# A change to a kernel

A Trainium2 kernel in Tile. Each change is traced through the code before it is run; then its result is given, and at the end why.

## The inputs

From the reference program:

~~~python
D_MODEL = 1024
BATCH = 1
SEQ = 512
DEPTH = 2
BLOCK_Q = 128
EPS = 1e-6
NEG_INF = -1e30
ROPE_THETA = 10000.0
MLA_HEADS = 8
MLA_Q_RANK = 256
MLA_KV_RANK = 128
MLA_NOPE = 64
MLA_ROPE = 32
MLA_QK = MLA_NOPE + MLA_ROPE
MLA_V = 64
SB_HEADS = 8
SB_DIM = 64
SB_WIDTH = SB_HEADS * SB_DIM
FOX_HEADS = 16
FOX_DIM = 64
FOX_WIDTH = FOX_HEADS * FOX_DIM
D_FF = ((8 * D_MODEL // 3 + 255) // 256) * 256
EVEN_IN = MLA_Q_RANK + MLA_KV_RANK + MLA_ROPE + 3 * SB_WIDTH
EVEN_OUT = MLA_HEADS * MLA_V + SB_WIDTH
ODD_IN = 3 * FOX_WIDTH + FOX_HEADS
ODD_OUT = FOX_WIDTH
DEPTH_2 = 1
N_MEM = 256
MLSTM_HEADS = 4
MLSTM_HEAD_DIM = D_MODEL // MLSTM_HEADS
MLSTM_DIM = MLSTM_HEADS * MLSTM_HEAD_DIM
MLSTM_CHUNK = 128
CONV_WIDTH = 4
SGU_GROUPS = 8
SGU_GROUP_DIM = D_MODEL // SGU_GROUPS
SGU_DIM = SGU_GROUPS * SGU_GROUP_DIM
SGU_CHUNK = 128
N_BRANCH = 2
IN_WIDTHS = (2 * MLSTM_DIM, MLSTM_DIM, MLSTM_DIM, MLSTM_HEADS, MLSTM_HEADS, SGU_DIM, SGU_DIM, N_BRANCH * D_MODEL)
def setup_inputs(seed=0):
    out = dict(first_inputs(seed))
    for name, value in second_inputs(seed + 1).items():
        if name != "x":
            out[name + "_2"] = value
    return out
def setup_inputs(seed=0):
    import zlib
    import numpy as np
    out = dict(_drawn_inputs(seed))
    spreads = {}
    factors = {'l0_mla_q_a_norm': 3.482,
     'l0_mla_q_norm': 2.677,
     'l0_mla_k_norm': 2.927,
     'norm_mix_g_2': 4.083,
     'b_gate_2': 8.0,
     'conv_b_2': 35.214,
     'mh_norm_g_2': 8.0,
     'sgu_norm_g_2': 5.923,
     'b_s_2': 5.2,
     'norm_x_g_2': 8.0,
     'norm_mem_g_2': 8.0,
     'norm_moe_g_2': 3.078,
     'b_rg_2': 29.988,
     'b_re_2': 19.912,
     'norm_f_g_2': 7.947}
    for name, (base, spread) in spreads.items():
        noise = np.random.default_rng([zlib.crc32(name.encode()), seed]).standard_normal(out[name].shape)
        drawn = base * np.exp(spread * noise) if base else spread * noise
        out[name] = __import__('jax').numpy.asarray(drawn.astype(out[name].dtype))
    for name, factor in factors.items():
        out[name] = (out[name] * factor).astype(out[name].dtype)
    return out
~~~

## The kernel

This version passes the check below. Parts that the changes do not touch are left out, as marked.

~~~python
from contextlib import ExitStack
import concourse.bass as bass
import concourse.tile as tile
from concourse import mybir
F32 = mybir.dt.float32
F32R = mybir.dt.float32r
BF = mybir.dt.bfloat16
I32 = mybir.dt.int32
U32 = mybir.dt.uint32
AF = mybir.ActivationFunctionType
ALU = mybir.AluOpType
AX = mybir.AxisListType
PSUM = bass.MemoryType.PSUM
D = 1024
# ... lines 15 to 28 left out
class K:
    def __init__(self, ctx, tc, a, o):
# ... lines 31 to 33 left out
        self.const = e(tc.tile_pool(name="const", bufs=1))
        self.rp = e(tc.tile_pool(name="rp", bufs=1))
        self.wstack = e(ExitStack())
        self.tmp = self.wstack.enter_context(tc.tile_pool(name="tmp", bufs=2))
        self.act = self.wstack.enter_context(tc.tile_pool(name="act", bufs=1))
        self.wp = self.wstack.enter_context(tc.tile_pool(name="wp", bufs=1))
        self.ps = e(tc.tile_pool(name="ps", bufs=4, space=PSUM))
        self.pt = e(tc.tile_pool(name="pt", bufs=2, space=PSUM))
        self.pa = e(tc.tile_pool(name="pa", bufs=2, space=PSUM))
# ... lines 43 to 47 left out
        nc.vector.tensor_scalar(self.ident[:], i[:], 0.0, None, op0=ALU.is_equal)
        self.identb = c.tile([128, 128], BF, name="identb")
        nc.vector.tensor_scalar(self.identb[:], i[:], 0.0, None, op0=ALU.is_equal)
        self.mask_q = c.tile([128, 128], BF, name="mask_q")
        nc.vector.tensor_scalar(self.mask_q[:], i[:], 0.0, -1e30, op0=ALU.is_gt, op1=ALU.mult)
        self.x = c.tile([128, 4, D], F32, name="x")
    def mark(self, name):
        pass
# ... lines 56 to 59 left out
    def mm(self):
        return self.ps.tile([128, 512], F32, name="mm", tag="mm")
    def tr(self):
        return self.pt.tile([128, 512], F32, name="tr", tag="tr")
    def wload(self, src, nk, C, raws=None):
        pieces = self.wpieces(src, nk, C, raws)
        p = next(pieces)
# ... lines 67 to 70 left out
    def wraw(self, src, k0, nk, C, eng=None):
        n = min(max(1, 2048 // C), nk - k0)
        raw = self.rp.tile([128, 2048], F32, name="raw", tag="raw", bufs=2)
        (eng or self.nc.sync).dma_start(raw[:, : n * C].rearrange("p (k c) -> p k c", c=C), src[:, k0:k0 + n, :])
        return raw
    def wpieces(self, src, nk, C, raws=None):
# ... lines 77 to 79 left out
        for k0 in range(0, nk, kb):
            n = min(kb, nk - k0)
            raw = raws.pop(0) if raws else self.wraw(src, k0, nk, C)
            for s0 in range(0, n, max(1, kb // 2)):
                m = min(max(1, kb // 2), n - s0)
                hi = self.wp.tile([128, 1024], F32R, name="whi", tag="whi", bufs=4)
                lo = self.wp.tile([128, 1024], F32R, name="wlo", tag="wlo", bufs=4)
                rr = raw[:, s0 * C:(s0 + m) * C]
                nc.scalar.copy(hi[:, : m * C], rr)
                nc.vector.tensor_tensor(out=lo[:, : m * C], in0=rr, in1=hi[:, : m * C].bitcast(F32), op=ALU.subtract)
                h3 = hi[:, : m * C].rearrange("p (k c) -> p k c", c=C)
                l3 = lo[:, : m * C].rearrange("p (k c) -> p k c", c=C)
# ... lines 92 to 101 left out
    def ws(self, *args, **kw):
        for _ in self.ws_steps(*args, **kw):
            pass
    def ws_steps(self, src, nk, C, hT, evac, N=512):
        nj = C // 128
        ps = [None] * nj
        for piece in self.wload(src, nk, C):
            for j in range(nj):
                if piece[0][0] == 0:
                    ps[j] = self.mm()
                for k, hi, lo in piece:
                    bh, bl = hT(k)
                    self.mm3(ps[j][:, :N], hi[:, j * 128:(j + 1) * 128], lo[:, j * 128:(j + 1) * 128], bh, bl, k == 0, k == nk - 1)
                if piece[-1][0] == nk - 1:
                    evac(j, ps[j])
                yield
    def narrow(self, src, hT, evac):
        nc = self.nc
        raw = self.rp.tile([128, 2048], F32, name="raw", tag="raw", bufs=2)[:, :256].rearrange("p (k c) -> p k c", c=32)
        both = self.wp.tile([128, 1024], F32R, name="whi", tag="whi", bufs=4)[:, :512].rearrange("p (k c) -> p k c", c=64)
        nc.sync.dma_start(raw, src)
        nc.scalar.copy(both[:, :, :32], raw)
        nc.vector.tensor_tensor(out=both[:, :, 32:], in0=raw, in1=both[:, :, :32].bitcast(F32), op=ALU.subtract)
        ps = self.mm()
        for k in range(8):
            for n in range(2):
                nc.tensor.matmul(ps[:64, :], both[:, k, :], hT(k)[n], start=k + n == 0, stop=k + n == 8)
        part = self.tmp.tile([128, D], F32, name="xn", tag="xn")[:64, :512]
        nc.scalar.copy(part, ps[:64, :])
        sel = self.tmp.tile([64, 36], F32, name="sel_n", tag="sel_n", bufs=1)
        nc.vector.tensor_reduce(out=sel[:, :32], in_=self.ident[:64, :64].rearrange("p (j f) -> p f j", f=32), op=ALU.add, axis=AX.X)
        nc.vector.tensor_copy(sel[:, 32:], sel[:, 4:8])
        ps = self.mm()
        nc.tensor.matmul(ps[:36, :], sel[:], part, start=True, stop=True)
        evac(0, ps)
    def ts(self, *args, **kw):
        for _ in self.ts_steps(*args, **kw):
            pass
    def ts_steps(self, src, nk, C, hT, evac, nt=4, first=False, last=False, whole=False, fine=False, bank=None, raws=None):
        ps = [None] * nt
        n = -(-nk // 2)
# ... lines 143 to 149 left out
        pieces = self.wload(src, nk, C, raws)
        for size in sizes:
            group = [kk for _ in range(size) for kk in next(pieces)]
            for t in range(nt):
                if group[0][0] == 0:
                    ps[t] = (bank or self.mm)()
                for k, hi, lo in group:
                    ah, al = hT(k)
                    sl = slice(t * 128, (t + 1) * 128)
                    self.mm3(ps[t][:, :C], ah[:, sl], al[:, sl], hi, lo, k == 0, k == nk - 1)
                    if (whole or fine) and k % 2 and k != group[-1][0]:
                        yield
                if group[-1][0] == nk - 1:
                    evac(t, ps[t])
                yield
    def rstd(self, out, ss, n, act=False):
        nc = self.nc
        w = ss.shape[-1]
        P = ss.shape[0]
        v = self.tmp.tile([128, 8], F32, name="rs_v", tag="rs_v")[:P, :w]
        r = self.tmp.tile([128, 8], F32, name="rs_r", tag="rs_r")[:P, :w]
        q = self.tmp.tile([128, 8], F32, name="rs_q", tag="rs_q")[:P, :w]
        tt = nc.vector.tensor_tensor
        nc.vector.tensor_scalar(v, ss, 1.0 / n, EPS, op0=ALU.mult, op1=ALU.add)
# ... lines 174 to 178 left out
        for i in range(1 if act else 3):
            if w == 1:
                nc.vector.scalar_tensor_tensor(q, r, v, r, op0=ALU.mult, op1=ALU.mult)
            else:
                tt(out=q, in0=r, in1=r, op=ALU.mult)
                tt(out=q, in0=q, in1=v, op=ALU.mult)
            nc.vector.tensor_scalar(q, q, -0.5, 1.5, op0=ALU.mult, op1=ALU.add)
            tt(out=out if act or i == 2 else r, in0=r, in1=q, op=ALU.mult)
    def bcast(self, src, n, name, pool=None, tag=None, eng=None, bufs=1):
        t = (pool or self.tmp).tile([128, n], F32, name=name, tag=tag or name, bufs=bufs)
        (eng or self.nc.gpsimd).dma_start(t[:], bass.AP(tensor=src.tensor, offset=src.offset, ap=[[0, 128], [1, n]]))
        return t
    def norm_tile(self, src, gb, n=D, act=True):
        nc = self.nc
        xn = self.tmp.tile([128, D], F32, name="xn", tag="xn")[:, :n]
        ss = self.tmp.tile([128, 1], F32, name="ss", tag="ss", bufs=4)
        nc.scalar.activation(xn, src, AF.Square, accum_out=ss[:])
        rs = self.tmp.tile([128, 1], F32, name="rs", tag="rs", bufs=4)
        self.rstd(rs[:], ss[:], n, act)
        nc.vector.scalar_tensor_tensor(xn, src, rs[:], gb, op0=ALU.mult, op1=ALU.mult)
        return xn
    def split_out(self, ps, hi, lo):
        self.nc.scalar.copy(hi, ps)
        self.nc.vector.tensor_tensor(out=lo, in0=ps, in1=hi.bitcast(F32), op=ALU.subtract)
    def to_T(self, src, nk, hi, lo, t):
        nc = self.nc
        for k0 in range(0, nk, 4):
            m = min(4, nk - k0)
            pt = self.tr()
            for k in range(m):
# ... lines 209 to 220 stand in the diff
        with self.tc.high_priority(offset=500):
            for t in range(4):
                xn[t] = self.norm_tile(self.x[:, t, :], gb[:])
                if not pinned:
                    self.to_T(xn[t], 8, hi, lo, t)
                elif t > 0:
                    self.to_T(xn[t - 1], 8, hi, lo, t - 1)
            if pinned:
                self.to_T(xn[3], 8, hi, lo, 3)
        self.nc = nc
        return lambda k: (hi[:, k], lo[:, k])
    def ffn(self, g, wgu, wdn):
        nc = self.nc
        gb = self.bcast(g, D, "gb")
        with self.tc.tile_pool(name="ff", bufs=1) as fp:
            def pair():
                return (fp.tile([128, 512], F32R, name="fhi", tag="fhi", bufs=13),
                        fp.tile([128, 512], F32R, name="flo", tag="flo", bufs=13))
            w0 = []
            for k0 in (0, 4):
                raw = self.rp.tile([128, 2048], F32, name="raw", tag="raw", bufs=2)
                nc.sync.dma_start(raw[:].rearrange("p (k c) -> p k c", c=512), wgu[0][:, k0:k0 + 4, :])
                for k in range(4):
# ... lines 244 to 250 stand in the diff
                    pg = {}
                    def evac(j, ps):
                        if j < 2:
                            sg = fp.tile([128, 512], F32, name="sg", tag="sg", bufs=3)
                            nc.scalar.activation(sg[:], ps[:], AF.Silu)
                            pg[j] = sg
                            return
                        sg = pg[j - 2]
                        hi, lo = pair()
                        nc.vector.tensor_tensor(out=sg[:], in0=sg[:], in1=ps[:], op=ALU.mult)
                        nc.scalar.copy(hi[:], sg[:])
                        nc.vector.tensor_tensor(out=lo[:], in0=sg[:], in1=hi[:].bitcast(F32), op=ALU.subtract)
                        hs.append((hi, lo))
                    if b == 0:
                        ps = [self.mm() for _ in range(4)]
                        for t in range(2):
                            sl = slice(t * 256, (t + 1) * 256)
                            for j in range(4):
                                js = slice(j * 128, (j + 1) * 128)
                                for k in range(8):
                                    bh, bl = hT(k)
                                    self.mm3(ps[j][:, sl], w0[k][0][:, js], w0[k][1][:, js], bh[:, sl], bl[:, sl], k == 0, k == 7)
                                if t == 1:
                                    evac(j, ps[j])
                    else:
                        self.ws(wgu[b], 8, 512, hT, evac)
                nk = 2 * (b1 - b0)
                for half in range(2):
                    def evac2(t, ps):
                        xs = self.x[:, t, half * 512:(half + 1) * 512]
                        nc.vector.tensor_tensor(out=xs, in0=xs, in1=ps[:], op=ALU.add)
                    self.ts(wdn[half][:, 2 * b0:2 * b1, :], nk, 512, lambda k: (hs[k][0][:], hs[k][1][:]), evac2, last=b0 > 0 and half == 1)
    def copy(self, i, out, src, scale=None):
        if i % 2:
            if scale is None:
                self.nc.vector.tensor_copy(out, src)
            else:
                self.nc.vector.tensor_scalar(out, src, scale, None, op0=ALU.mult)
        else:
            if scale is None:
                self.nc.scalar.copy(out, src)
            else:
                self.nc.scalar.mul(out, src, scale)
    def attn_steps(self, pool, pairs):
        nc = self.nc
        po = {}
        def logits(s):
# ... lines 298 to 301 left out
            for h in range(2):
# ... lines 303 to 309 left out
                nc.scalar.activation(p[:, :n], ps[:, :n], AF.Exp, bias=nm[:], accum_out=l[:])
# ... lines 311 to 314 left out
        def turn(s, ps):
            i = s % 4
            out = []
            for h, p in enumerate(ps):
# ... lines 319 to 323 left out
                self.copy(i + h, pT[:, :n], pt[:, :n])
                out.append(pT)
            return out
        def values(s, pTs):
            v, ohi, olo = pairs[s // 4][3:]
            i = s % 4
            if i == 0:
                po[s // 4] = self.mm()
# ... lines 332 to 347 left out
    def sb_head(self, pool, q, k, v, po):
        nc = self.nc
        sps = {}
        for kb in (3, 2, 1, 0):
            n = 512 - kb * 128
            z = self.mm()
# ... lines 354 to 373 left out
            else:
                xn = self.tmp.tile([128, 2, 512], F32R, name="xn", tag="xn")
                sph, spl = xn[:, 0], xn[:, 1]
                nc.vector.tensor_copy(sph[:, :n], sp[:, :n])
                nc.vector.tensor_tensor(out=spl[:, :n], in0=sp[:, :n], in1=sph[:, :n].bitcast(F32), op=ALU.subtract)
# ... lines 379 to 412 left out
    def rope(self, pool, x, t, H):
        nc = self.nc
        g = nc.gpsimd
        c = self.cos[:, t:t + 1, :].to_broadcast([128, H, 16])
        s = self.sin[:, t:t + 1, :].to_broadcast([128, H, 16])
        r1, r2 = x[:, :, 64:80], x[:, :, 80:96]
        m = [pool.tile([128, H, 16], F32, name=f"rp{i}", tag=f"rp{i}", bufs=2) for i in range(4)]
# ... lines 420 to 423 left out
        g.tensor_tensor(out=r1, in0=m[0][:], in1=m[1][:], op=ALU.subtract)
        g.tensor_tensor(out=r2, in0=m[2][:], in1=m[3][:], op=ALU.add)
    def heads_T(self, src, H, w, dst, t, scale=None):
        nc = self.nc
        for h0 in range(0, H, 4):
# ... lines 429 to 432 left out
            self.copy(t, dst[:w, h0:h0 + m, t * 128:(t + 1) * 128], pt[:w, : m * 128].rearrange("p (h c) -> p h c", c=128), scale)
# ... lines 434 to 436 left out
    def even_(self):
        nc, a, tc = self.nc, self.a, self.tc
        ex = tc.tile_pool
# ... lines 440 to 445 left out
        for t in range(4):
            sync.dma_start(self.x[:, t, :], x3[:, t, :])
            if t == 0:
                gb = self.bcast(a["l0_attn_norm"], D, "gb", eng=sync)
# ... lines 450 to 452 left out
        hT = self.norm_T(gb, True)
# ... lines 454 to 465 left out
        with ex(name="e_act", bufs=1) as ea:
# ... lines 467 to 472 left out
            with ex(name="e_pre", bufs=1) as ep:
# ... lines 474 to 484 left out
                self.mark("e.A")
                def ev_a(t, ps):
                    pj = ep.tile([128, 416], F32, name="pj", tag="pj", bufs=2)
                    nc.scalar.copy(pj[:], ps[:, :416])
# ... lines 489 to 491 left out
                    nc.scalar.activation(scr[:], pj[:, 384:], AF.Square, accum_out=krs[:, t:t + 1])
                    nc.vector.tensor_tensor(out=krr[:, t, 64:], in0=pj[:, 384:], in1=kg[:, 64:], op=ALU.mult)
                    self.rope(ep, krr[:, t:t + 1, :], t, 1)
                self.ts(a["w_a"], 8, 416, hT, ev_a, first=True, raws=raws)
                self.mark("e.MLAprep")
# ... lines 497 to 503 left out
                for g in range(2):
                    def ev_uq(t, ps):
                        x = ep.tile([128, 4, 96], F32, name="qtm", tag="qtm", bufs=4)
                        sc = ep.tile([128, 4, 96], F32, name="qsc", tag="qsc", bufs=2)
                        ss = ep.tile([128, 4], F32, name="ss4", tag="ss4", bufs=2)
# ... lines 509 to 518 left out
                    def ev_kv(t, ps):
                        x = ep.tile([128, 4, 96], F32, name="ktm", tag="qtm", bufs=4)
                        sc = ep.tile([128, 4, 96], F32, name="ksc", tag="qsc", bufs=2)
                        ss = ep.tile([128, 4], F32, name="ss4", tag="ss4", bufs=2)
# ... lines 523 to 552 left out
            with ex(name="e_at", bufs=1) as ep:
# ... lines 554 to 558 left out
                steps = self.attn_steps(ep, pairs)
                fill = rest
                for pr in range(4):
# ... lines 562 to 575 left out
                    for h in range(2):
                        hh = 2 * pr + h
# ... lines 578 to 586 left out
    def odd(self):
        nc, a, tc = self.nc, self.a, self.tc
        self.table("natural_log_exp_and_others")
        hT = self.norm_T(self.bcast(a["l1_attn_norm"], D, "gb"))
        with tc.tile_pool(name="o_act", bufs=1) as oa:
# ... lines 592 to 611 left out
            with tc.tile_pool(name="o_f", bufs=1) as of:
# ... lines 613 to 636 left out
            with tc.tile_pool(name="o_at", bufs=1) as ep:
                qk = {}
                def proj(b):
                    for n in "qk":
                        qk[n, b] = ep.tile([128, 4, 512], F32, name="f" + n, tag="f" + n, bufs=2)
                    def ev(t, ps):
                        x = tm[t % 2]
                        ss = ep.tile([128, 8], F32, name="ss8", tag="ss8", bufs=2)
# ... lines 645 to 649 left out
                        hs = slice(b * 4, b * 4 + 4)
# ... lines 651 to 683 left out
    def mixer(self):
        nc, a, tc = self.nc, self.a, self.tc
        g = nc.gpsimd
        tt = nc.vector.tensor_tensor
        stt = nc.vector.scalar_tensor_tensor
        self.table("natural_log_exp_and_others")
        hT = self.norm_T(self.bcast(a["m_norm_mix"], D, "gb"))
        with tc.tile_pool(name="m_act", bufs=1) as ma:
# ... lines 692 to 695 left out
            C = ma.tile([128, 4, 2, 257], F32, name="C", tag="C")
# ... lines 697 to 699 left out
            cb = ma.tile([128, 16], F32, name="cb")
# ... lines 701 to 711 left out
            with tc.tile_pool(name="m_if", bufs=1) as mi:
# ... lines 713 to 724 left out
                sel = mi.tile([4, 4], F32, name="sel")
# ... lines 726 to 773 left out
            with mw as mp:
                def conv(dst, blk):
                    def ev(j, ps):
                        T = blk * 4 + j
# ... lines 778 to 791 left out
                for c in range(4):
                    num = mp.tile([128, 4, 257], F32, name="num", tag="num", bufs=1)
                    ss = mp.tile([128, 4], F32, name="mss", tag="mss", bufs=2)
                    for h in range(4):
# ... lines 796 to 798 left out
                        E = mp.tile([128, 128], F32, name="E", tag="E", bufs=3)
# ... lines 800 to 829 left out
                    r = mp.tile([128, 4], F32, name="mr", tag="mr", bufs=2)
# ... lines 831 to 849 left out
                self.mark("m.sv")
                for blk in range(2):
# ... lines 852 to 854 left out
                    self.ts(a["m_w_sv"][blk], 8, 512, hT, ev_sv)
                self.mark("m.sgu")
                sgg = self.bcast(a["m_sgu_norm"], D, "gb")
                for t in range(4):
                    xs = vb[:, t, :]
                    sc = self.tmp.tile([128, D], F32, name="xn", tag="xn")
                    s1 = mp.tile([128, 1], F32, name="sgs", tag="sgs", bufs=2)
                    s2 = mp.tile([128, 1], F32, name="sgr", tag="sgr", bufs=2)
                    nc.scalar.activation(sc[:], xs, AF.Square, scale=0.5, accum_out=s1[:])
                    self.rstd(s2[:], s1[:], D)
                    nc.vector.tensor_scalar(s2[:], s2[:], 0.5, None, op0=ALU.mult)
                    stt(xs, xs, s2[:], sgg[:], op0=ALU.mult, op1=ALU.mult)
# ... lines 867 to 873 left out
                g.tensor_tensor(out=wsT[:], in0=wsT[:], in1=mk[:, None, :].to_broadcast([128, 8, 128]), op=ALU.mult)
# ... lines 875 to 879 left out
                self.mark("m.u")
                for blk in range(2):
# ... lines 882 to 887 left out
                    self.ts(a["m_w_u"][blk], 8, 512, hT, ev_u)
                def gate(w, dst, bias, after=None):
                    for blk in range(2):
                        if bias is not None:
                            gb = self.bcast(bias[blk * 512:(blk + 1) * 512], 512, *(("gb2", mp) if blk else ("gb",)))
                        def ev(t, ps):
# ... lines 894 to 896 left out
                            else:
                                tt(out=th[:], in0=ps[:], in1=gb[:], op=ALU.add)
                                nc.scalar.activation(th[:], th[:], AF.Tanh, scale=0.5)
                            d = dst(t)[:, blk * 512:(blk + 1) * 512]
                            stt(d, th[:], 1.0, d, op0=ALU.add, op1=ALU.mult)
                            if after:
                                after(blk, t)
                        self.ts(w[blk], 8, 512, hT, ev, last=after is not None)
                ya = lambda t: qT[:, t].rearrange("p a b -> p (a b)")
                self.mark("m.gates")
# ... lines 907 to 909 left out
                for blk, old in enumerate(("kT", "va")):
                    yT[blk] = ma.tile([128, 2, 4, 512], F32R, name=f"yT{blk}", tag=old)
# ... lines 912 to 916 left out
            self.cross_mem(ma.tile([128, 2, D], F32, name="mem", tag="C"))
            self.out_proj(a["m_w_out"], *[[yT[k // 4][:, i, k % 4] for k in range(8)] for i in range(2)])
    def cross_mem(self, mem):
# ... lines 920 to 922 left out
        xm = self.xstack.enter_context(self.tc.tile_pool(name="x_mem", bufs=1, side="right"))
# ... lines 924 to 926 left out
        gm = self.bcast(a["x_norm_mem"], D, "gb2", xm)
# ... lines 928 to 930 left out
    def cross(self, n1, n2, n3):
        nc, a, tc = self.nc, self.a, self.tc
        tt = nc.vector.tensor_tensor
        with tc.tile_pool(name="x_act", bufs=1) as xa:
            kT = xa.tile([128, 8, 256], F32, name="xkT")
            v = xa.tile([128, 2, D], F32, name="xv")
            qT = xa.tile([128, 8, 512], F32, name="xqT")
            mT = self.mT
            for b in range(2):
                self.ws(a["x_w_k"][b], 8, 512, mT, lambda j, ps: self.copy(j, kT[:, 4 * b + j, :], ps[:, :256]), N=256)
            for b in range(2):
                self.ts(a["x_w_v"][b], 8, 512, mT, lambda t, ps: self.copy(t, v[:, t, b * 512:(b + 1) * 512], ps[:]), nt=2)
            self.xstack.close()
            self.pieces, self.rings, self.next_piece = [], [], 0
            self.order = [(p, r) for p in range(16) for r in range(12)]
            self.total = n1 + n2 + n3
            self.n3 = n3 - 2
            self.ring(n1, "ring1", side="right")
            self.mark("x.q")
            hT = self.norm_T(self.bcast(a["x_norm_x"], D, "gb"))
            for b in range(2):
                self.ws(a["x_w_q"][b], 8, 512, hT, lambda j, ps: self.copy(j, qT[:, 4 * b + j, :], ps[:]))
            ohi, olo = self.new_T()
            self.mark("x.attn")
            def logits(s):
# ... lines 956 to 962 left out
                p = xa.tile([128, 256], F32, name="xp", tag="xp", bufs=5)
                l = xa.tile([128, 1], F32, name="xl", tag="xl", bufs=4)
                nc.scalar.activation(p[:], ps[:, :256], AF.Exp, bias=nm[:], scale=0.0625, accum_out=l[:])
# ... lines 966 to 968 left out
            def values(s, p):
                h, i = s // 4, s % 4
                if i == 0:
                    po[h] = [self.mm(), self.mm()]
# ... lines 973 to 975 left out
                pT = xa.tile([128, 256], F32, name="xpT", tag="xp", bufs=5)
                self.copy(i, pT[:], pt[:, :256])
# ... lines 978 to 989 left out
        self.ring(n2, "ring2", side="right")
        self.x_out = a["x_w_o"], [ohi[:, k] for k in range(8)], [olo[:, k] for k in range(8)]
    def piece(self):
# ... lines 993 to 1001 left out
        t = pool.tile([128, 2048], F32, name="raw", tag=tag, bufs=n)[:].rearrange("p (a b) -> p a b", a=2)
# ... lines 1003 to 1020 left out
    def ring(self, n, name, pool=None, **kw):
        self.rings.append((n, pool or self.ctx.enter_context(self.tc.tile_pool(name=name, bufs=1, **kw)), name if pool else "ring"))
        for i in range(n):
            self.piece()
    def moe(self, out):
        nc, a, tc = self.nc, self.a, self.tc
        g = nc.gpsimd
        tt = nc.vector.tensor_tensor
        stt = nc.vector.scalar_tensor_tensor
# ... lines 1030 to 1032 left out
        T, E = 64, 32
        ma = e(tc.tile_pool(name="moe_a", bufs=1, side="right"))
        code = ma.tile([128, 4, E], F32, name="code")
# ... lines 1036 to 1043 left out
        io = ma.tile([128, 128], F32, name="io")
# ... lines 1045 to 1051 left out
        g.iota(io[:], pattern=[[1, 128]], base=1, channel_multiplier=0, allow_small_or_imprecise_dtypes=True)
        nc.gpsimd.dma_start(gc[:], a["e_norm_c"])
        pe = Pinned(nc.tensor, tc)
        def gather(sel, early=()):
            xe = []
            def rows(ps, k0, ts_, flat=False):
                for k in range(2):
                    ks = slice((k0 + k) * 128, (k0 + k + 1) * 128)
                    for t in ts_:
                        for i in range(2):
                            pe.matmul(ps[:, k * 256:(k + 1) * 256], hs[t][i][:, ks], sel(t), start=t + i == 0 and not (flat and k), stop=t + i == 4, skip_group_check=flat)
            first = [self.at() for _ in early[:2]]
            for ts_ in early:
                for k0, ps in zip((0, 2), first):
                    rows(ps, k0, ts_, True)
                yield xe
            for k0 in range(0, 8, 2):
                if first:
                    ps = first.pop(0)
                    rows(ps, k0, (3,), True)
                else:
                    ps = self.at()
                    rows(ps, k0, range(4))
                xe.append(xp.tile([128, 2, 256], F32, name="xe", tag="xe", bufs=4))
                for k in range(2):
                    o, col = ps[:, k * 256:(k + 1) * 256], gc[:, k0 + k:k0 + k + 1]
                    if k0 % 4:
                        ts(xe[-1][:, k, :], o, col, None, op0=ALU.mult)
                    else:
                        nc.scalar.mul(xe[-1][:, k, :], o, col)
                yield xe
        with tc.tile_pool(name="moe_r", bufs=1, side="right") as mr:
            def T_(shape, name, dt=F32):
                return mr.tile(shape, dt, name=name)
            bias = self.bcast(a["e_b"], 36, "e_bias", mr)
            wr = T_([128, 8, 36], "wr")
            nc.gpsimd.dma_start(wr[:], a["e_w_r"])
            pair, part = T_([128, 36], "pair"), T_([128, 128], "part")
            tt(out=pair[:], in0=self.ident[:, :36], in1=self.ident[:, T:T + 36], op=ALU.add)
            g.memset(part[:], 0.0)
            L = T_([128, 4, 36], "L")
            rs = T_([128, 4], "rs")
            sb = T_([128, 128], "strict_b", BF)
            ob = T_([128, 128], "ones_b", BF)
            nc.vector.tensor_scalar(sb[:], self.jp[:], 0.0, None, op0=ALU.is_gt)
            g.memset(ob[:], 1.0)
# ... lines 1098 to 1104 stand in the diff
                ss = mr.tile([128, 1], F32, name="ss", tag="ss", bufs=4)
                hT = mr.tile([128, 8, 128], F32, name="rhT", tag="rhT", bufs=2)
                for k0 in (0, 4):
                    pt = self.tr()
# ... lines 1109 to 1115 stand in the diff
                for k in range(8):
                    nc.tensor.matmul(ps[k % 2 * T:k % 2 * T + 36, :128], wr[:, k, :], hT[:, k, :], start=k < 2, stop=k > 5)
                for i, p in enumerate((slice(0, 36), slice(T, T + 36))):
                    self.copy(i, part[p, :], ps[p, :128])
                yield
                nc.tensor.matmul(ps[:, 128:164], part[:], pair[:], start=True, stop=True)
                stt(L[:, t, :], ps[:, 128:164], rs[:, t:t + 1], bias[:], op0=ALU.mult, op1=ALU.add)
            self.mark("out_proj")
            for _ in self.out_steps(*self.x_out, 0, 0, 8):
                pass
            ways = [route(t) for t in range(4)]
# ... lines 1127 to 1151 stand in the diff
                red(out=m[:, r], in_=v, op=ALU.max, axis=AX.X)
                for t in range(r.start, r.stop):
                    stt(q[:, t], v[:, t - r.start], m[:, t:t + 1], desc[:, :n], op0=ALU.is_equal, op1=ALU.mult)
                red(out=j[:, r], in_=q[:, r], op=ALU.max, axis=AX.X)
                tt(out=q[:, r], in0=desc[:, None, :n].to_broadcast([128, r.stop - r.start, n]), in1=bc(j[:, r], n), op=ALU.is_equal)
            gm, v1, v2, jx = (T_([128, 4], n) for n in ("gm", "v1", "v2", "jx"))
            og, pen = (T_([128, 4, 4], n) for n in ("og", "pen"))
            em, o1, o2, cnt = (T_([128, 4, E], n) for n in ("em", "o1", "o2", "cnt"))
            cb = T_([128, 4, E], "cnt_b", BF)
            def choose(r):
                first_max(L[:, r, 0:4], 4, r, gm, og, jx)
                ts(pen[:, r], og[:, r], 2e30, -1e30, op0=ALU.mult, op1=ALU.add)
                for t in range(r.start, r.stop):
                    tt(out=em[:, t].rearrange("p (g j) -> p g j", j=8), in0=L[:, t, 4:36].rearrange("p (g j) -> p g j", j=8), in1=pen[:, t, :, None].to_broadcast([128, 4, 8]), op=ALU.min)
                first_max(em[:, r], E, r, v1, o1, jx)
                stt(em[:, r], o1[:, r], -2e30, em[:, r], op0=ALU.mult, op1=ALU.add)
# ... lines 1168 to 1184 stand in the diff
            nc.scalar.activation(ex[:], ex[:], AF.Exp)
            red(out=pg[:], in_=ex[:], op=ALU.add, axis=AX.X)
            nc.vector.reciprocal(pg[:], pg[:])
            tt(out=e2[:], in0=v2[:], in1=v1[:], op=ALU.subtract)
            nc.scalar.activation(e2[:], e2[:], AF.Exp)
            ts(dn[:], e2[:], 1.0, None, op0=ALU.add)
            nc.vector.reciprocal(dn[:], dn[:])
            tt(out=dn[:], in0=dn[:], in1=pg[:], op=ALU.mult)
            tt(out=e2[:], in0=e2[:], in1=dn[:], op=ALU.mult)
            tt(out=dn[:], in0=dn[:], in1=rs[:], op=ALU.mult)
            tt(out=e2[:], in0=e2[:], in1=rs[:], op=ALU.mult)
            tt(out=o1[:], in0=o1[:], in1=bc(dn, E), op=ALU.mult)
            tt(out=o2[:], in0=o2[:], in1=bc(e2, E), op=ALU.mult)
            tt(out=gate[:, :, :, 0:2], in0=o1[:].rearrange("p t (a b) -> p t a b", b=2), in1=o2[:].rearrange("p t (a b) -> p t a b", b=2), op=ALU.add)
            nc.vector.tensor_copy(gate[:, :, :, 2], bc(rs, E // 2))
            pc = self.at()
            for u in range(4):
                nc.tensor.matmul(pc[:, :E], ob[:], cb[:, u, :], start=u == 0, stop=u == 3)
            nc.vector.tensor_copy(tot[:], pc[:, :E])
        self.table("silu_and_others")
        mp = e(tc.tile_pool(name="moe_w", bufs=1, side="right", reuse_waits="tile"))
        self.mp, self.xp = mp, xp
        def hidden(pg, pu, gs, r, n=1):
            sg = mp.tile([128, 512], F32, name="sg", tag="sgm", bufs=1)
            nc.scalar.activation(sg[:], pg[:], AF.Silu, scale=r)
            for c in range(n):
                sl = slice(c * 512 // n, (c + 1) * 512 // n)
                stt(sg[:, sl], sg[:, sl], gs, pu[:, sl], op0=ALU.mult, op1=ALU.mult)
            return sg
        def turn(sg, n=1):
            hT = mp.tile([128, 4, 128], F32, name="hT", tag="hT", bufs=1)
            flat = hT[:].rearrange("p f s -> p (f s)")
            for c in range(n):
                pt = self.mm()
                sl = slice(c * 512 // n, (c + 1) * 512 // n)
                for f in range(sl.start, sl.stop, 128):
                    pe.transpose(pt[:, f:f + 128], sg[:, f:f + 128], self.ident[:])
                nc.scalar.copy(flat[:, sl], pt[:, sl])
            return hT
        def scatter(sel, cols, n):
            pt = self.tr()
            for t in range(4):
                pe.transpose(pt[:, t * 128:(t + 1) * 128], sel(t).bitcast(F32), self.ident[:])
            sT = mp.tile([128, 512], F32R, name="sT", tag="sT", bufs=2)
            nc.scalar.copy(sT[:], pt[:])
            pc = self.tr()
            for t in range(4):
                pe.matmul(pc[:, :n], sel(t).bitcast(F32), cols(t), start=t == 0, stop=t == 3)
# ... lines 1233 to 1235 left out
        def split_y(i, py):
            y = [mp.tile([128, 512], F32R, name=f"y{n}{i}", tag=f"y{n}" if i == 0 else t, bufs=1) for n, t in (("h", "hT"), ("l", "sgm"))]
            self.split_out(py[:], y[0][:], y[1][:])
            return slice(i * 512, (i + 1) * 512), y[0][:], y[1][:]
        def quarters(y):
            sl, yh, yl = y
            return [(slice(sl.start + c, sl.start + c + 256), yh[:, c:c + 256], yl[:, c:c + 256]) for c in (0, 256)]
# ... lines 1243 to 1253 left out
        def block_rows(j):
# ... lines 1255 to 1259 left out
            o3 = oh[:, None, :E].to_broadcast([128, 4, E])
            tt(out=pr_[:], in0=code[:], in1=o3, op=ALU.mult)
            red(out=cj[:], in_=pr_[:], op=ALU.add, axis=AX.X)
            ts(cj[:], cj[:], oh[:, E:E + 1], None, op0=ALU.subtract)
# ... lines 1264 to 1267 left out
            sel = ma.tile([128, 4, 128], F32R, name="sel_j", tag="sel", bufs=1)
            tt(out=sel[:], in0=cj[:, :, None].to_broadcast([128, 4, 128]), in1=io[:, None, :].to_broadcast([128, 4, 128]), op=ALU.is_equal)
            xe = []
            for i in range(2):
                xs = mp.tile([128, 512], F32, name="xs_j", tag=("yh", "yl")[i], bufs=1)
                ps = self.at()
                sl = slice(i * 512, (i + 1) * 512)
                for t in range(4):
                    pe.matmul(ps[:], sel[:, t, :], hs[t][0][:, sl], start=t == 0, stop=False)
                    pe.matmul(ps[:], sel[:, t, :], hs[t][1][:, sl], start=False, stop=t == 3)
                self.copy(i, xs[:], ps[:])
# ... lines 1279 to 1281 left out
                k4 = slice(4 * i, 4 * i + 4)
                xe.append(xp.tile([128, 4, 128], F32, name="xe_j", tag="xe", bufs=4))
                tt(out=xe[i][:], in0=pt[:].rearrange("p (k s) -> p k s", s=128), in1=gc[:, k4, None].to_broadcast([128, 4, 128]), op=ALU.mult)
            return (xe,) + scatter(lambda t: sel[:, t, :], lambda t: gj[:, t, :], 2)
        def block(rows, weights):
            xe, sT, gs = rows
            pg, pu = self.mm(), self.mm()
            for k in range(0, 8, 2):
                w = weights(k // 2)
                for kk in range(2):
                    for o, c in ((pg, 0), (pu, 512)):
                        pe.matmul(o[:], xe[k // 4][:, k % 4 + kk, :], w[:, kk, c:c + 512], start=k + kk == 0, stop=k + kk == 7)
            sg = hidden(pg, pu, gs[:, 0:1], gs[:, 1:2])
            hT = turn(sg)
            ys = []
            for i in range(2):
                py = self.mm()
                w = weights(4 + i)[:].rearrange("p a (b c) -> p (a b) c", c=512)
                for f in range(4):
                    pe.matmul(py[:], hT[:, f, :], w[:, f], start=f == 0, stop=f == 3)
                ys.append(split_y(i, py))
            return sT, ys
        def split():
# ... lines 1305 to 1310 left out
            stt(few[:, 0], to2[:, :, 1], 64.0, few[:, 0], op0=ALU.is_gt, op1=ALU.mult)
# ... lines 1312 to 1315 left out
            ts(few[:, 1], rowi[:].to_broadcast([128, h]), 32.0, 1 / 32, op0=ALU.is_lt, op1=ALU.mult)
            tt(out=second[:], in0=few[:, 0], in1=few[:, 1], op=ALU.mult)
            stt(second[:], rowi[:].to_broadcast([128, h]), 64.0, second[:], op0=ALU.is_ge, op1=ALU.add)
            tt(out=w[:], in0=code[:], in1=cap[:, None, :].to_broadcast([128, 4, E]), op=ALU.is_le)
            tt(out=slot[:], in0=code[:], in1=w[:], op=ALU.mult)
            s1, s2 = (slot[:].rearrange("p t (a b) -> p t a b", b=2)[:, :, :, i] for i in range(2))
            w2 = w[:, :, :h]
            stt(w2, s1, 1.0, few[:, 0:1].to_broadcast([128, 4, h]), op0=ALU.is_ge, op1=ALU.mult)
# ... lines 1324 to 1328 left out
        def further():
            q = xp.tile([128, 16, E], F32, name="ov_q", tag="xe", bufs=4)[:]
            tmp = mp.tile([128, 5, E], F32, name="ov", tag="pr_j", bufs=1)[:]
            nb, cum, one, ej, bj, cj = tmp[:, 0], tmp[:, 1], tmp[:, 2], tmp[:, 3, :16], tmp[:, 3, 16:], tmp[:, 4, :16]
            g.memset(one, 1.0)
            tt(out=cum, in0=tot[:], in1=cap[:], op=ALU.subtract)
            ts(nb, cum, 0.0, None, op0=ALU.is_gt)
            for i in (1, 2, 3):
                stt(nb, cum, 128.0 * i, nb, op0=ALU.is_gt, op1=ALU.add)
            nc.vector.tensor_tensor_scan(cum, one, nb, 0.0, op0=ALU.mult, op1=ALU.add)
            j16 = io[:, :16, None].to_broadcast([128, 16, E])
            tt(out=q, in0=cum[:, None, :].to_broadcast([128, 16, E]), in1=j16, op=ALU.is_lt)
            red(out=ej, in_=q, op=ALU.add, axis=AX.X)
            ts(ej, ej, float(E - 1), 1.0, op0=ALU.min, op1=ALU.add)
            tt(out=ohb[:, :, :E], in0=io[:, None, :E].to_broadcast([128, 16, E]), in1=ej[:, :, None].to_broadcast([128, 16, E]), op=ALU.is_equal)
            tt(out=nb, in0=cum, in1=nb, op=ALU.subtract)
            tt(out=q, in0=ohb[:, :, :E], in1=nb[:, None, :].to_broadcast([128, 16, E]), op=ALU.mult)
            red(out=bj, in_=q, op=ALU.add, axis=AX.X)
            tt(out=q, in0=ohb[:, :, :E], in1=cap[:, None, :].to_broadcast([128, 16, E]), op=ALU.mult)
            red(out=cj, in_=q, op=ALU.add, axis=AX.X)
            tt(out=bj, in0=io[:, :16], in1=bj, op=ALU.subtract)
            stt(cj, bj, 128.0, cj, op0=ALU.mult, op1=ALU.add)
# ... lines 1351 to 1358 left out
        def quad(Q):
            sel = ma.tile([128, 4, 2, 128], F32R, name="sel", tag="sel", bufs=1)
            for t in range(4):
                for p in range(2):
                    c0 = 4 * Q + 2 * p
                    ts(sel[:, t, p], io[:], slot[:, t, c0:c0 + 1], None, op0=ALU.is_equal)
                    stt(sel[:, t, p], io[:], slot[:, t, c0 + 1:c0 + 2], sel[:, t, p].bitcast(F32), op0=ALU.is_equal, op1=ALU.add)
            return sel, gather(lambda t: sel[:, t].rearrange("p a s -> p (a s)"))
        def pair(P, sel):
            sT, gs = scatter(lambda t: sel[:, t, P % 2], lambda t: gate[:, t, P, :], 3)
            if P < 2:
                nc.vector.tensor_copy(gs[T:, 0:1], gs[T:, 1:2])
            else:
                ts(gs[:, 1:2], gs[:, 1:2], gs[:, 0:1], second[:, P:P + 1], op0=ALU.subtract, op1=ALU.mult)
                tt(out=gs[:, 0:1], in0=gs[:, 0:1], in1=gs[:, 1:2], op=ALU.add)
            return sT, gs
        def parts(P):
            if P < 2:
                return [(0, T, slice(0, 1)), (T, T, slice(1, 2))]
            x = nc.values_load(regs[0:1, 33 + P:34 + P], engines=[mybir.EngineType.PE], min_val=0, max_val=1)
            return [(0, 32, bass.ds(x, 1)), (32, 32, slice(0, 1)), (64, 64, slice(1, 2))]
        last = iter(())
        def over():
            ws = [self.place() for _ in range(2)]
            n_over = nc.values_load(regs[0:1, 0:1], min_val=0, max_val=15)
            with tc.For_i(0, n_over, 1) as j:
# ... lines 1385 to 1389 left out
                for _ in self.finish(combine(sT, quarters(ys[0]) + quarters(ys[1])), 0):
                    pass
        for P in range(16):
            Q, pr = P // 2, P % 2
            if P == 15:
                norm = self.final(out, pe, fc, ones)
                next(norm)
            self.mark(f"moe{Q}.{pr}")
            runs = parts(P)
            pg, pu = self.mm(), self.mm()
            for k in range(8):
                if k % 2 == 0:
                    next(last, None)
                    next(last, None)
                w = take()
                for o, c in ((pg, 0), (pu, 512)):
                    for s0, n, h in runs:
                        pe.matmul(o[s0:s0 + n, :], xe[k // 2][:, k % 2, 128 * pr + s0:128 * pr + s0 + n], w[:, h, c:c + 512], start=k == 0, stop=k == 7)
                self.piece()
                if not pr and k in (0, 2, 4):
                    next(steps, None)
                if P == 15 and k in (1, 2):
                    next(norm)
                if P == 0 and k == 6:
                    cols = pair(0, sel)
            sT, gs = cols
            sg = hidden(pg, pu, gs[:, 0:1], gs[:, 2:3], 1 + P // 15)
            if pr and Q < 7:
                xe = next(steps)
            if not pr:
                cols = pair(P + 1, sel)
            hT = turn(sg, 1 + P // 15)
            if P == 15:
                self.table("natural_log_exp_and_others")
            if pr and Q < 7:
                next(steps)
                cols = pair(P + 1, sel)
            if P == 0:
                split()
            if not pr and Q < 7:
                sel, steps = quad(Q + 1)
# ... lines 1431 to 1448 left out
                    y = [xp.tile([128, 256], F32R, name=f"y{n}x", tag="xe", bufs=4)[:] for n in "hl"]
# ... lines 1450 to 1460 left out
    def place(self):
        n, pool, tag = self.rings[0]
        return pool.tile([128, 2, D], F32, name="ring", tag=tag, bufs=n)
    def final(self, out, pe, gain, ones):
        nc, mp = self.nc, self.mp
        self.o_ss = mp.tile([128, 4, 4], F32, name="fss")
        self.tmp = mp
# ... lines 1468 to 1471 left out
        gb = self.place()
# ... lines 1473 to 1481 left out
    def finish(self, steps, i):
        nc, ss = self.nc, self.o_ss
        tt = nc.vector.tensor_tensor
# ... lines 1485 to 1513 left out
    def out_proj(self, w, hi, lo, done=(0, 0)):
# ... lines 1515 to 1613 left out
~~~

## The check

Each version is built for the chip and then run in the instruction-level simulator with its race detector on. The run must end, and the outputs must be finite and agree with the reference within bounds. A version can fail by a data race, a semaphore race, a deadlock, NaN or inf, wrong values, a read of memory that it has not written, or a refusal by the build. The simulator fills memory that was never written with NaN and refuses most reads of bytes that still belong to an earlier tile. Tile gives a tile its slot at its first write; tiles of one tag take their slots in the order in which the code first writes them, while other ready work may be reordered; a deadlock over slots is found when the kernel is built.

## Change 1, to the kernel above

~~~diff
--- before.py
+++ after.py
@@ -209,12 +209,12 @@
                 nc.tensor.transpose(pt[:, k * 128:(k + 1) * 128], src[:, (k0 + k) * 128:(k0 + k + 1) * 128], self.ident[:])
             p3 = pt[:, : m * 128].rearrange("p (k c) -> p k c", c=128)
             self.split_out(p3, hi[:, k0:k0 + m, t * 128:(t + 1) * 128], lo[:, k0:k0 + m, t * 128:(t + 1) * 128])
-    def new_T(self, nk=8, N=512):
-        hi = self.act.tile([128, nk, N], F32R, name="hThi", tag="hThi")
-        lo = self.act.tile([128, nk, N], F32R, name="hTlo", tag="hTlo")
+    def new_T(self, pool=None):
+        hi = (pool or self.act).tile([128, 8, 512], F32R, name="hThi", tag="hThi")
+        lo = (pool or self.act).tile([128, 8, 512], F32R, name="hTlo", tag="hTlo")
         return hi, lo
-    def norm_T(self, gb, pinned=False):
-        hi, lo = self.new_T()
+    def norm_T(self, gb, pinned=False, pool=None):
+        hi, lo = self.new_T(pool)
         nc, xn = self.nc, {}
         if pinned:
             self.nc = Engines(nc, scalar=Pinned(self.nc.scalar, self.tc))
@@ -244,7 +244,7 @@
                     hi, lo = pair()
                     self.split_out(raw[:, k * 512:(k + 1) * 512], hi[:], lo[:])
                     w0.append((hi, lo))
-            hT = self.norm_T(gb)
+            hT = self.norm_T(gb, pool=fp)
             for (b0, b1) in ((0, 6), (6, 11)):
                 hs = []
                 for b in range(b0, b1):
@@ -1098,7 +1098,7 @@
             desc = T_([128, E], "desc")
             ts(desc[:], io[:, :E], -1.0, E + 1.0, op0=ALU.mult, op1=ALU.add)
             tt(out=wr[:], in0=wr[:], in1=gc[:, :, None].to_broadcast([128, 8, 36]), op=ALU.mult)
-            self.tmp = mr
+            old, self.tmp = self.tmp, mr
             sel = ma.tile([128, 4, 2, 128], F32R, name="sel", tag="sel", bufs=1)
             def route(t):
                 xt = self.x[:, t, :]
@@ -1109,7 +1109,7 @@
                     for k in range(4):
                         nc.tensor.transpose(pt[:, k * 128:(k + 1) * 128], xt[:, (k0 + k) * 128:(k0 + k + 1) * 128], self.ident[:])
                     self.copy(k0 // 4 if t < 2 else 0, hT[:, k0:k0 + 4, :], pt[:].rearrange("p (k c) -> p k c", c=128))
-                nc.scalar.activation(sel[:].rearrange("p t a s -> p (t a s)"), xt, AF.Square, accum_out=ss[:])
+                nc.scalar.activation(old.tile([128, D], F32, name="xn", tag="xn")[:], xt, AF.Square, accum_out=ss[:])
                 self.rstd(rs[:, t:t + 1], ss[:], D, True)
                 yield
                 ps = self.at()
@@ -1127,25 +1127,6 @@
             for i, _ in enumerate(self.out_steps(*self.x_out, 1, 0, 8, last=True, fine=True)):
                 if 6 < i < 13:
                     next(ways[(i - 7) // 3], None)
-            self.mark("router")
-            for t in range(4):
-                if t < 3:
-                    next(ways[t + 1], None)
-                for _ in ways[t]:
-                    pass
-            for way in ways:
-                for _ in way:
-                    pass
-            self.ring(2, "raw", self.rp)
-            self.wstack.close()
-            hx = e(tc.tile_pool(name="moe_h", bufs=1, reuse_waits="tile"))
-            xp = e(tc.tile_pool(name="moe_x", bufs=1, reuse_waits="tile"))
-            hs = [[hx.tile([128, D], F32R, name=f"h{n}{t}") for n in "hl"] for t in range(4)]
-            for t in range(4):
-                xt, (hh, hl) = self.x[:, t, :], hs[t]
-                self.copy(t < 2, hh[:], xt)
-                (nc.vector if t == 1 else g).tensor_tensor(out=hl[:], in0=xt, in1=hh[:].bitcast(F32), op=ALU.subtract)
-            self.ring(self.n3, "ring3")
             def bc(t, n):
                 return t[:, :, None].to_broadcast([128, t.shape[1], n])
             def first_max(v, n, r, m, q, j):
@@ -1168,17 +1149,39 @@
                 first_max(em[:, r], E, r, v2, o2, jx)
                 tt(out=cb[:, r], in0=o1[:, r], in1=o2[:, r], op=ALU.add)
                 tt(out=cnt[:, r], in0=o1[:, r], in1=o2[:, r], op=ALU.add)
+            def place(r):
+                choose(r)
+                pr = self.mm()
+                for t in range(r.start, r.stop):
+                    for u in range(t + 1):
+                        pe.matmul(pr[:, t * E:(t + 1) * E], (sb if u == t else ob)[:], cb[:, u, :], start=u == 0, stop=u == t)
+                stt(code[:, r], pr[:, r.start * E:r.stop * E].rearrange("p (t e) -> p t e", e=E), 1.0, cnt[:, r], op0=ALU.add, op1=ALU.mult)
+                for t in range(r.start, r.stop):
+                    tt(out=sel[:, t].rearrange("p a (b s) -> p (a b) s", s=T), in0=code[:, t, :4][:, :, None].to_broadcast([128, 4, T]), in1=io[:, None, :T].to_broadcast([128, 4, T]), op=ALU.is_equal)
+            self.mark("router")
+            for t in range(4):
+                if t < 3:
+                    next(ways[t + 1], None)
+                for _ in ways[t]:
+                    pass
+                if t == 1:
+                    with tc.high_priority(offset=200):
+                        place(slice(0, 2))
+            self.ring(2, "raw", self.rp)
+            self.wstack.close()
+            hx = e(tc.tile_pool(name="moe_h", bufs=1, reuse_waits="tile"))
+            xp = e(tc.tile_pool(name="moe_x", bufs=1, reuse_waits="tile"))
+            hs = [[hx.tile([128, D], F32R, name=f"h{n}{t}") for n in "hl"] for t in range(4)]
+            for t in range(4):
+                xt, (hh, hl) = self.x[:, t, :], hs[t]
+                self.copy(t < 2, hh[:], xt)
+                (nc.vector if t == 1 else g).tensor_tensor(out=hl[:], in0=xt, in1=hh[:].bitcast(F32), op=ALU.subtract)
+            self.ring(self.n3, "ring3")
             with tc.high_priority(offset=200):
                 steps = gather(lambda t: sel[:, t].rearrange("p a s -> p (a s)"), ((0, 1), (2,)))
-                for r in (slice(0, 2), slice(2, 3), slice(3, 4)):
-                    choose(r)
-                    pr = self.mm()
-                    for t in range(r.start, r.stop):
-                        for u in range(t + 1):
-                            pe.matmul(pr[:, t * E:(t + 1) * E], (sb if u == t else ob)[:], cb[:, u, :], start=u == 0, stop=u == t)
-                    stt(code[:, r], pr[:, r.start * E:r.stop * E].rearrange("p (t e) -> p t e", e=E), 1.0, cnt[:, r], op0=ALU.add, op1=ALU.mult)
-                    for t in range(r.start, r.stop):
-                        tt(out=sel[:, t].rearrange("p a (b s) -> p (a b) s", s=T), in0=code[:, t, :4][:, :, None].to_broadcast([128, 4, T]), in1=io[:, None, :T].to_broadcast([128, 4, T]), op=ALU.is_equal)
+                xe = next(steps)
+                for r in (slice(2, 3), slice(3, 4)):
+                    place(r)
                     xe = next(steps)
             ex, pg, e2, dn = pen, gm, jx, v1
             tt(out=ex[:], in0=L[:, :, 0:4], in1=bc(gm, 4), op=ALU.subtract)
~~~

### Trace

1. The diff, hunk by hunk.
 - `new_T(self, nk=8, N=512)` becomes `new_T(self, pool=None)`: fixed shape [128, 8, 512] F32R, tags `hThi` and `hTlo`, from `pool or self.act`.
 - `norm_T` gains `pool=None` and passes it on.
 - `ffn` calls `self.norm_T(gb, pool=fp)`: its pair moves from `act` to pool `ff`.
 - `moe`: `old, self.tmp = self.tmp, mr`.
 - `route`: the Square output goes to `old.tile([128, D], F32, name="xn", tag="xn")` instead of `sel`.
 - The router loop, ring, `wstack.close()` and `hs` build move below `choose`; the second drain loop over `ways` goes.
 - A local `place(r)` holds the former loop body. It is called for `slice(0, 2)` after route 1, then for `slice(2, 3)` and `slice(3, 4)` around `next(steps)`.

2. Callers of `new_T` and `norm_T`. Printed calls are `self.new_T()` in `cross`, `self.norm_T(gb, True)`, and `norm_T(self.bcast(...))`. All bind correctly; `True` still lands on `pinned`. Both old defaults give the shape that is now fixed. The lines that build `mT` are left out, so a call with a count there cannot be ruled on.

3. The ffn tile lifetime. The lambda `lambda k: (hi[:, k], lo[:, k])` is read by `mm3` at b = 0 and by `self.ws` for b = 1 to 10. All of these stand inside `with self.tc.tile_pool(name="ff", bufs=1)`. Each tag is allocated once per pool, so one slot serves it. `to_T` writes every k and every t: k0 = 0 and 4 with m = 4, t = 0 to 3, columns `t * 128:(t + 1) * 128`. Every byte read has a writer.

4. Does `ff` still fit? The known per-partition bytes are these.
 - `ff`: 13 × 2048 × 2 = 53248, `sg` 3 × 2048 = 6144, new pair 2 × 16384 = 32768; together 92160.
 - `act`: the pair of tags 32768, still held for attention outputs.
 - `wp`: 8 × 4096 = 32768.
 - `rp`: 2 × 8192 = 16384.
 - `tmp`: `xn` 8192, `gb` 4096, about 0.6 KiB of small tiles.
 - `const`: `x` 16384, `ident` 512, `identb` 256, `mask_q` 256, plus an unseen index tile.

 That makes 92160 + 32768 + 32768 + 16384 + 12288 + 17408 = 203776 bytes, with small tiles about 204400. The Trainium skill's SBUF page gives about 208 KiB usable, which is 212992. Some 8.5 KB remain for unseen tiles of `const`, `tmp` and `act`. The visible clue (the index tile `jp` of 512 B) uses about 0.5 KB. The printed sum fits; the hidden part remains a risk.

5. The Square scratch. Is `old` still open when each route runs? `self.tmp` is `wstack`'s `tmp` pool up to that line. Each route's Square must be traced before `self.wstack.close()`. The `out_steps` loop advances `ways[(i - 7) // 3]` for i = 7 to 12, so `ways[0]` gets three nexts and `ways[1]` three. A route has two yields, so both are exhausted. In the router loop, t = 0 finds nothing left, t = 1 starts `ways[2]`, t = 2 starts `ways[3]` and drains `ways[2]`, t = 3 drains `ways[3]`. Every Square is traced before the close. The scratch output is never read, and `accum_out=ss[:]` is unchanged. The shape [128, 1024] F32 equals the tag's 4096 bytes.

6. The removed second drain loop. After t = 3 the first loop has drained `ways[0]` to `ways[3]` by `for _ in ways[t]`. The removed loop therefore had no instruction left to issue.

7. The early `place(slice(0, 2))`. Are its inputs written? It runs at t == 1 after `ways[1]` is drained, so `stt(L[:, t, :], ...)` has been traced for t = 0 and 1. `first_max` and `choose` slice by `r`; they read `L[:, 0:2]` and write columns 0 and 1 of `gm`, `v1`, `o1`, `cb` and `cnt`. `desc`, `sb`, `ob`, `io` and `pe` come earlier in the code. `bc`, `first_max`, the `T_` tiles and `choose` now precede the call.

8. The matmuls in `place`. For t = 0: u = 0, `sb`, start and stop both true, columns 0:32. For t = 1: u = 0 with `ob` starts, u = 1 with `sb` stops, columns 32:64. The PSUM page says `first_mm` clears bits but not data over the bank, and the first group is closed by then, so columns 0:32 keep their values. For `slice(2, 3)` three matmuls read `cb[:, 0..2]`; for `slice(3, 4)` four read all. `stt` reads `pr[:, 0:64]`, `[:, 64:96]` and `[:, 96:128]`, exactly what was written. Operands and engines are those of the moved lines.

9. `sel` bytes. The former Square wrote the whole tile; now only `place` does. Its output `sel[:, t]` covers 4 × 64 = 256 elements, the full [2, 128]. Does `gather` read only placed rows? Its first `next` runs rows for t in (0, 1), the second for t = 2, the third for t = 3 with k0 = 0. These follow `place(0:2)`, `place(2:3)` and `place(3:4)` respectively. The three nexts match the former count, and no unwritten row is touched.

10. PSUM slots and possible cycles. `pr` takes an `mm` bank after `out_steps` has evacuated its own in code order; its reader `stt` needs only DVE and PE. Route 2 has by then reached only its first yield, before its `self.at()`. Routes 2 and 3 take and release `at` tiles before `gather` asks for two. `pe` is `Pinned`, whose body is left out; `place(0:2)` reads rows of `L` from routes 0 and 1 only, and a chain among pinned matmuls likely points backwards in code order. The raised priority cannot make it wait on a later route, and no slot cycle appears.

11. Memory reuse after the close. `hx` and `xp` may land on the `xn` slots and on the `x_out` tiles. Tile generates the semaphores, and each tile's release depends on all its accessors. The Square writes are recorded accessors of `xn`, so a new `h` tile follows them. `place(0:2)` touches only `mr`, `ma` and PSUM, none of which closes there. `hs` is still written in code before the first `next(steps)`.

12. Names. The local `place` does not shadow `self.place()`, used in `over` and `final`. Its `t` and `u` are local. `o1`, `v1` and `jx` are reused only after the last `place`.

13. Weighing. No data, slot or order fault follows from the printed lines. The riskiest new access is the Square into `old`'s `xn`, closed by the drain `for _ in ways[t]` standing before `self.wstack.close()`. The remaining doubts are the 32 KiB added to `ff`, which fits in the printed sum, and callers of `new_T` in left-out lines. The forecast is that the version passes.

Verdict before the run: it passes the check (chance of passing: 83 in 100).

### Result

The version passed the check.

## Why change 1 passed

A near version produced NaN or inf:

~~~text
NonfiniteError: dt.float32@x_87_set:[[4096, 128], [1, 256]]_acted has 32678 nonfinite elements, 99.725341796875%
~~~

From that version to this one:

~~~diff
--- before.py
+++ after.py
@@ -1099,5 +1099,5 @@
             ts(desc[:], io[:, :E], -1.0, E + 1.0, op0=ALU.mult, op1=ALU.add)
             tt(out=wr[:], in0=wr[:], in1=gc[:, :, None].to_broadcast([128, 8, 36]), op=ALU.mult)
-            self.tmp = mr
+            old, self.tmp = self.tmp, mr
             sel = ma.tile([128, 4, 2, 128], F32R, name="sel", tag="sel", bufs=1)
             def route(t):
@@ -1110,5 +1110,5 @@
                         nc.tensor.transpose(pt[:, k * 128:(k + 1) * 128], xt[:, (k0 + k) * 128:(k0 + k + 1) * 128], self.ident[:])
                     self.copy(k0 // 4 if t < 2 else 0, hT[:, k0:k0 + 4, :], pt[:].rearrange("p (k c) -> p k c", c=128))
-                nc.scalar.activation(sel[:].rearrange("p t a s -> p (t a s)"), xt, AF.Square, accum_out=ss[:])
+                nc.scalar.activation(old.tile([128, D], F32, name="xn", tag="xn")[:], xt, AF.Square, accum_out=ss[:])
                 self.rstd(rs[:, t:t + 1], ss[:], D, True)
                 yield
~~~

The easiest place to break is `sel`. `place(slice(0, 2))` now runs at `t == 1`, writing the 0/1 rows `sel[:, 0:2]`. `ways[3]` is first advanced one trip later, by `next(ways[t + 1], None)` at t = 2, and its Square comes before its first yield. That Square used to cover all of `sel`: [128, 4, 2, 128] is 1024 elements, as wide as `xt`. The line that keeps the change right is `nc.scalar.activation(old.tile([128, D], F32, name="xn", tag="xn")[:], xt, AF.Square, accum_out=ss[:])`, whose scratch is read by nobody.

In the near version the Square still wrote `sel`. `place` later rewrites only `sel[:, 2]` and `sel[:, 3]`, so `gather` multiplied rows of t = 0 and 1 by squares of `x` instead of 0 and 1. The message reports 32678 nonfinite of 128 × 256 = 32768 elements; the step of 4096 fits a slice of `self.x`. Overflow further on is likely, but the message does not name the path.

Before the change every `choose`, and every write of its 0/1 rows into `sel`, followed all four Squares, so no Square could wipe a placed row. The order comes from the code: Tile tracks write-after-write dependencies and keeps the two writes as traced, so the later one stands.

`old` is valid because the loop drains every route before `self.wstack.close()`.

On a chip. No chip run of this version is shown, and a pass in the simulator leaves that open.

The trace in hindsight. The forecast was right. Step 9 came closest to the deciding point: "The former Square wrote the whole tile; now only `place` does." It checked coverage, but did not say that route 3's Square follows `place(slice(0, 2))` and would have wiped rows 0 and 1. Step 5 supplies the order, and closes the lifetime of `old`. Step 13 names the lifetime as the riskiest access, not the overwrite avoided.

The sums of step 4 recount to 92160 and 203776.

Steps 2, 4 and 10 rested partly on left-out lines: callers of `new_T`, hidden tiles beside `ff`, the body of `Pinned`. The pass settles all three for this build: the calls bind, the pools fit, no slot deadlock.

To carry over. When a step that writes a buffer is moved ahead of later iterations of a loop, check whether those iterations still use that buffer as whole-tile scratch before its reader runs.
